# A change to a kernel

A Trainium2 kernel in raw Bass. Each change is traced through the code before it is run; then its result is given, and at the end why.

## The inputs

From the reference program:

~~~python
D_MODEL = 1024
BATCH = 1
SEQ = 1024
DEPTH = 1
HEAD_DIM = 64
N_SWA_HEADS = 8
N_SWA_KV = 2
WINDOW = 128
BLOCK = 128
N_DSA_HEADS = 4
N_IDX_HEADS = 4
IDX_DIM = 64
TOPK_MAX = 256
N_MEM_HEADS = 4
MEM_LEN = 256
N_BRANCH = 3
D_FF = 4 * D_MODEL
ROPE_THETA = 10000.0
EPS = 1e-6
SWA_WIDTH = N_SWA_HEADS * HEAD_DIM
SWA_KV_WIDTH = N_SWA_KV * HEAD_DIM
DSA_WIDTH = N_DSA_HEADS * HEAD_DIM
MEM_WIDTH = N_MEM_HEADS * HEAD_DIM
IN_SPLITS = (SWA_WIDTH, SWA_KV_WIDTH, SWA_KV_WIDTH,
             DSA_WIDTH, HEAD_DIM, HEAD_DIM,
             N_IDX_HEADS * IDX_DIM, IDX_DIM, N_IDX_HEADS,
             MEM_WIDTH, N_BRANCH * D_MODEL)
D_IN = sum(IN_SPLITS)
D_MIX = D_MODEL
D_MLSTM = D_MIX // 2
D_POOL = D_MIX - D_MLSTM
N_MLSTM_HEADS = 4
HEAD_DIM_2 = D_MLSTM // N_MLSTM_HEADS
POOL_WINDOWS = (2, 4, 8, 16)
N_POOL_GROUPS = len(POOL_WINDOWS)
POOL_GROUP_DIM = D_POOL // N_POOL_GROUPS
N_DIRS = 2
N_GATE_COLS = N_DIRS * 2 * N_MLSTM_HEADS
D_FF_2 = 4 * D_MODEL
CHUNK = 128
def setup_inputs(seed=0):
    out = dict(first_inputs(seed))
    for name, value in second_inputs(seed + 1).items():
        if name != "x":
            out[name + "_2"] = value
    return out
def setup_inputs(seed=0):
    import zlib
    import numpy as np
    out = dict(_drawn_inputs(seed))
    spreads = {}
    factors = {'g_mix': 5.251,
     'b_gate': 8.0,
     'sinks': 33.816,
     'g_mem': 8.0,
     'g_mlp': 2.777,
     'b_igate_2': 41.58,
     'g_head_2': 5.01}
    for name, (base, spread) in spreads.items():
        noise = np.random.default_rng([zlib.crc32(name.encode()), seed]).standard_normal(out[name].shape)
        drawn = base * np.exp(spread * noise) if base else spread * noise
        out[name] = __import__('jax').numpy.asarray(drawn.astype(out[name].dtype))
    for name, factor in factors.items():
        out[name] = (out[name] * factor).astype(out[name].dtype)
    return out
~~~

## The kernel

This version passes the check below. Parts that the changes do not touch are left out, as marked.

~~~python
import numpy as np
import concourse.bass as bass
from concourse import mybir
from collections import namedtuple
from contextlib import ExitStack
def build(nc, a, out):
    f32, f32r, i32 = mybir.dt.float32, mybir.dt.float32r, mybir.dt.int32
    ALU = mybir.AluOpType
    ACT = mybir.ActivationFunctionType
    AX = mybir.AxisListType
    ds = bass.ds
    P = 128
    S, D = 1024, 1024
# ... lines 14 to 27 left out
    gates_d = nc.dram_tensor("gates_scratch", (3 * D, S), f32).ap()
# ... lines 29 to 36 left out
    yh_d = nc.dram_tensor("yb_hi_scratch", (512, S), f32).ap()
    yl_d = nc.dram_tensor("yb_lo_scratch", (512, S), f32).ap()
    ctx = ExitStack()
    with ctx:
        BASE = (nc.sbuf_base + 31) // 32 * 32
        def at(name, shape, dt, offset):
            return nc.alloc_sbuf_tensor_at(name, shape, dt, offset=BASE + offset)
        CH = 8 * 512 * 4
        W = [(at(f"w{i}_hi", [P, 8, 512], f32r, 2 * i * CH),
              at(f"w{i}_lo", [P, 8, 512], f32r, (2 * i + 1) * CH)) for i in range(2)]
        NRAW = 4
        RAW0 = 4 * CH
        raw = at("w_raw", [P, NRAW, 512], f32, RAW0)
        SLOT0 = RAW0 + NRAW * 2048
        SLOT = 32768
        s0, s1, s2, s3 = [SLOT0 + i * SLOT for i in range(4)]
        MISC = SLOT0 + 4 * SLOT
        nc.alloc_sbuf_tensor("arena", [P, MISC + 8000 + BASE - nc.sbuf_base], mybir.dt.uint8)
        def act_pair(name, o):
            return (at(name + "_hi", [P, 8, HALF], f32r, o), at(name + "_lo", [P, 8, HALF], f32r, o + SLOT // 2))
        mcur = [MISC]
        def misc(name, shape, dt=f32):
            n = 4
            for v in shape[1:]:
                n *= v
            t = at(name, shape, dt, mcur[0])
            mcur[0] += (n + 31) // 32 * 32
            assert mcur[0] <= MISC + 8000, name
            return t
        ident = misc("ident", [P, P])
        cols = misc("cols", [P, P])
        ss = misc("ss", [P, 10])
        rst = misc("rst", [P, 3, 10])
        posT = misc("posT", [P, NT])
        sink_in = misc("sink_in", [P, 8])
        sink = misc("sink", [P, 8])
        mx = misc("mx", [P, 2, 4])
        nm = misc("nm", [P, 2, 4])
# ... lines 75 to 80 stand in the diff
        cand = misc("cand", [P, 6], i32)
        cnt = misc("cnt", [P, 6])
        tie = misc("tie", [P, 6])
        drop = misc("drop", [P, 6], i32)
        izero = misc("izero", [P, 1], i32)
        zero = misc("zero", [P, 1])
        one = misc("one", [P, 1])
        amod = misc("amod", [P, 16])
        gbias = misc("gbias", [8, 2])
        mpc = misc("mpc", [8, 17])
        hss = misc("hss", [P, 3, 32])
        nd = misc("nd", [P, 2, 4])
        smask = misc("smask", [P, 256])
        rowv = misc("rowv", [P, D])
        c_gmix, c_gmem, c_bgate, c_gmlp, c_gmix2, c_gffn2, c_ghead, c_pool, c_c = \
            0, 8, 16, 40, 48, 56, 64, 68, 72
        c_ada = 80
        NV = 128
        hT = [act_pair("hT0", s0), act_pair("hT1", s1)]
        xin = at("xin", [P, NT, D], f32, s2)
        q_sT = at("q_sT", [P, 4, S], f32, s2)
        k_sT = at("k_sT", [P, 2, S], f32, s2 + 16384)
        q_mT = at("q_mT", [P, 2, 4, 512], f32, 2 * CH)[:, :, :, 256:512].rearrange("p c k q -> p (c k) q")
        q_iT = [at(f"q_iT{h}", [P, S], f32r, s2 + 4096 * h if h < 3 else s3 + 10240) for h in range(4)]
        k_iT = [at("k_iT_hi", [P, S], f32r, mcur[0] - 4096), at("k_iT_lo", [P, S], f32r, s3)]
        q_dT = at("q_dT", [P, 2, S], f32, s2 + 24576)
        v_s = at("v_s", [P, NT, P], f32, s3)
        k_dT = at("k_dT", [P, S], f32, s3 + 4096)
        v_d = at("v_d", [P, NT, HD], f32, s3 + 8192)
        k_mT = at("k_mT", [P, 2, MEM], f32, s3 + 10240)
        v_m = at("v_m", [P, 2, MEM], f32, s3 + 12288)
        cosT = at("cosT", [P, NT, HD], f32, s3 + 14336)
        sinT = at("sinT", [P, NT, HD], f32, s3 + 16384)
        t3 = s3 + 18432
        ra, rb, qr = [[at(f"rope_{n}{i}", [P, 512], f32, t3 + 7168 * i + 2048 * j) for i in range(2)]
                      for j, n in enumerate("abq")]
        kd = [at(f"rope_k{i}", [P, 256], f32, t3 + 7168 * i + 6144) for i in range(2)]
        pr = at("probs", [P, 3, 4, 256], f32, t3)
# ... lines 119 to 135 left out
        gearly = [at(f"gstage_early{i}", [P, 512], f32, t3 + 6144 + 2048 * i) for i in range(2)]
# ... lines 137 to 193 left out
        Nx = at("Nx", [P, 2, 4, P + 1], f32, s1 + 24864)
        kn = [at(f"kn{c}", [P, 512], f32, (s2 if c < 4 else s3 + 16384) + 2048 * (c % 4)) for c in range(8)]
        Ew = at("Ew", [P, 2, 512], f32, s3 + 24576)
        ROWV = mcur[0] - 4096
        anti = at("anti", [P, P], f32, ROWV)
        dmask = at("dmask", [P, 2, P], f32, s3 + 4608)
        qc = at("qcols", [P, 3, 8, 8], f32, ROWV + 512)
        bc = at("bcast", [P, 8, 17], f32, ROWV + 1280)
        ec = at("ecols", [P, 4, 8, 8], f32, ROWV + 1824)
        sg = at("sg", [P, 2, 512], f32, s1 + 16544)
        yv = at("yv", [P, 2, 512], f32, s1 + 20640)
        yT = [act_pair("yT0", s2), act_pair("yT1", s3)]
        bank = [ctx.enter_context(nc.psum_tensor(f"bank{i}", [P, 512], f32)) for i in range(8)]
        XB = bank[4:]
        bit_f = XB[3][:, 0:32]
        bit_i, keep = [XB[3][:, o:o + n].bitcast(i32) for o, n in ((32, 32), (64, 6))]
        def sem(name):
            return ctx.enter_context(nc.semaphore(name))
        w_in = [sem(f"w_in{i}") for i in range(NRAW)]
        w_hi, w_lo = sem("w_hi"), sem("w_lo")
        group_done, group_free = sem("group_done"), sem("group_free")
        vec_in, mem_in, mask_made, ident_made, ifr_made = [sem(n) for n in
            ("vec_in", "mem_in", "mask_made", "ident_made", "ifr_made")]
        x_in = [sem(f"x_in{i}") for i in range(4)]
        n_ss, n_v, n_sq, n_xn, n_tr, n_hi, n_lo = [sem("norm_" + n) for n in
            ("sums", "inv", "sqrt", "xn", "tr", "hi", "lo")]
        pos_f, cols_tr, cols_ok = sem("pos_f"), sem("cols_tr"), sem("cols_ok")
        tab_r, tab_s = sem("tab_r"), sem("tab_s")
        r_ab, r_q, r_tr, r_ev, qm_mm, qm_ev = [sem(n) for n in ("rope_ab", "rope_q", "rope_tr", "rope_ev", "qm_mm", "qm_ev")]
        at_sc, at_s, at_mx, at_ex, at_p, at_tr, at_pt, at_pv, at_oh, at_ol = [sem("at_" + n) for n in
            ("sc", "s", "mx", "ex", "p", "tr", "pt", "pv", "oh", "ol")]
        at_od = [sem("at_od0"), sem("at_od1")]
        tk_cand, tk_sign = sem("topk_candidate"), sem("topk_signs")
        chain = sem("chain")
        r_lo = sem("rope_lo")
        is_sc, is_r, is_s = sem("isc_scores"), sem("isc_relu"), sem("isc_sum")
        g_out = [sem("gate_out0"), sem("gate_out1")]
# ... lines 231 to 236 stand in the diff
        n_mod, n_mod2 = sem("norm_mod"), sem("norm_mod_odd")
        so_out = [sem("so_out0"), sem("so_out1")]
        wp_in, p_in, p_mix, p_mm, p_hi, p_lo, p_out = [sem("pool_" + n) for n in
            ("w", "in", "mix", "mm", "hi", "lo", "out")]
        gb_in, c_made, vx_one, l_g2, l_rev, l_tr, l_rows, l_e, l_l, l_mp, l_colt, l_colj, l_col, l_ec, l_ce = [
            sem("lstm_" + n) for n in ("gb", "const", "one", "g2", "rev", "tr", "rows", "e", "l", "mp", "colt", "colj",
                                       "col", "ec", "ce")]
        m_s, m_e, m_x, m_vw, m_sw, m_p1, m_p2, m_nf, m_h, m_p3, m_c = [sem("rec_" + n) for n in
            ("s", "e", "x", "vw", "sw", "p1", "p2", "nf", "h", "p3", "c")]
        m_nx, m_nd = sem("rec_nx"), sem("rec_nd")
        rows_out, eb_in = sem("rows_out"), [sem(f"eb_in{i}") for i in range(4)]
        k_tr, k_n = sem("keys_tr"), sem("keys_n")
        y_sq, y_v, y_rt, y_n, y_tr, y_v2, y_hi, y_lo = [sem("y_" + n) for n in
            ("sq", "v", "rt", "n", "tr", "v2", "hi", "lo")]
        yb_in, x2_in = [[sem(f"{n}{i}") for i in range(2)] for n in ("yb_in", "x2_in")]
        y_sg = [sem("y_sg0"), sem("y_sg1")]
        gt_x, mod_out = sem("gt_x"), sem("mod_out")
        out_done = sem("out_done")
        st_in, st_m, st_s, st_hi, st_lo = [sem("st_in0"), sem("st_in1")], sem("st_m"), sem("st_s"), sem("st_hi"), sem("st_lo")
        X_LOADS = 16
        lo_in, la_in, l_part = x_in, [sem(f"late_rest{i}") for i in range(3)], sem("local_part")
        xs_in, x_add = [sem("xs_in0"), sem("xs_in1")], sem("x_add")
        Late = namedtuple("Late", "sem base")
        u_in, ho_c, ho_s = [Late(xs_in[0], 80), Late(xs_in[1], 48)], [Late(s, 384) for s in g_out], [Late(s, 64) for s in st_in]
        a_in = [Late(la_in[0], 48), Late(la_in[1], 48), Late(la_in[2], 32), Late(o_in, 128)]
        b_in = [Late(s, 48) for s in x_in]
        xr_out, xr_in = Late(vec_in, 192), Late(mem_in, 16)
        w_s, wq_hi, wq_lo, made, c_add, c_rl, c_sq = [Late(s, 24) for s in (at_sc, at_s, at_mx, at_ex, at_pv, at_oh, at_ol)]
        sn = [Late(s, 24) for s in (at_p, at_tr, at_pt)]
        h_s, f_tr, h_f, h_hi, h_lo, ht_d, ht_p = [Late(s, 24) for s in (r_ab, r_q, r_tr, r_ev, is_sc, is_r, is_s)]
        a_hi, a_lo, b_hi, b_lo, b_s = [Late(s, 32) for s in (tk_cand, tk_sign, d_s, d_ex, d_p)]
        st_done, bk_done = Late(d_tr, 48), Late(d_pt, 48)
        ev, f_r, f_gt = Late(d_sc, 16), Late(d_pv, 16), Late(gt_x, 16)
        w1 = a["w_in"][0]
        def kpieces(w, col, width):
            return [w[k * P:(k + 1) * P, col:col + width] for k in range(8)]
        def wide(w, row, tiles=4):
# ... lines 274 to 277 left out
        GG, GP, GO = 28, 76, 124
        HELD = 40
        def gate_tile(n):
            return (n // 2, n % 2) if n < 40 else (20 + n % 4, (n - 40) // 4)
        def gate_bank(n):
            return 3 if n >= HELD else n % 4
        SLICES = [(n, k) for n in range(HELD, 48) for k in (0, 2, 4, 6)]
        AHEAD = (4, 8, 12, 16, 20, 22, 24, 28, 32)
        BEHIND = (6, 10, 14, 17, 20, 23, 26, 29, 32)
        GATE_AT = {0: 40, 1: 41, 2: 42, 3: 43, 4: 44, 6: 45, 7: 46, 8: 47}
# ... lines 288 to 296 left out
        gstage = [at(f"gstage{i}", [P, 512], f32, mcur[0] - 4096 + 2048 * i) for i in range(2)]
# ... lines 298 to 355 left out
        def sum_bank(p, j):
            return bank[(0 if p in CHAIN_X else 4) + j]
# ... lines 358 to 366 left out
        def _(sp):
# ... lines 368 to 374 left out
            for j in range(4):
# ... lines 376 to 378 left out
                for name, row, n in (("g_mix", c_gmix, 8), ("g_mem", c_gmem, 8), ("b_gate", c_bgate, 24),
# ... lines 380 to 404 left out
            sp.wait_ge(group_done, GG + 44)
# ... lines 406 to 411 left out
            for b in range(2):
                sp.wait_ge(g_out[b], 16 * 24)
            for n in range(8):
# ... lines 415 to 420 left out
                sp.dma_start(stage[n % 2][:, :, :], gates_d[:, 0:HALF]
                             .rearrange("(b k p) q -> p b k q", b=3, p=P)[:, :, n, :]).then_inc(st_in[n % 2], 16)
            sp.wait_ge(group_done, GP + 24)
            def local_gate(j):
                if j >= 4:
                    sp.wait_ge(l_part, j - 3)
                sp.dma_start(late[:, 2 + j % 4, :], gates_d[j * P:(j + 1) * P, HALF:S]).then_inc(lo_in[j % 4], 16)
            def other_gates(j):
# ... lines 429 to 432 left out
                sp.dma_start(late[:, 2 * (j % 3):2 * (j % 3) + 2, :], gates_d[:, HALF:S]
# ... lines 434 to 797 left out
        def _(act):
# ... lines 799 to 814 left out
            def norm_hi(n0, groups):
                for n, (dst, gain, w) in enumerate(groups):
                    act.wait_ge(n_tr, n0 + n + 1)
                    A_(dst, XB[(n0 + n) % 4][:, 0:w], ACT.Copy, scale=cols[:, gain:gain + 1]).then_inc(n_hi, 1)
# ... lines 819 to 829 left out
            for g in range(4):
                act.wait_ge(group_done, g + 1)
                A_(k_mT[:, g, :] if g < 2 else v_m[:, g - 2, :], bank[g % 4][:, 0:256], ACT.Copy).then_inc(group_free, 1)
            act.wait_ge(tab_r, 1)
            A_(sinT[:, :, 0:32], red[:, :, :], ACT.Sin).then_inc(tab_s, 1)
            A_(ang[:, :, :], red[:, :, :], ACT.Sin, scale=0.5).then_inc(tab_s, 1)
            def rope_evac(r, kind, t):
# ... lines 837 to 839 left out
                if kind == 0:
                    A_(q_sT[:, :, ts], x, ACT.Copy, scale=0.125).then_inc(r_ev, 1)
                elif kind == 1:
                    A_(k_sT[:, :, ts], x[:, 0:2, :], ACT.Copy)
                    A_(q_dT[:, :, ts], x[:, 2:4, :], ACT.Copy, scale=0.125).then_inc(r_ev, 1)
# ... lines 845 to 850 left out
            def att_exp(u):
# ... lines 852 to 854 left out
                for i in range(4):
                    A_(pr[:, u % 3, i, 0:nk], pr[:, u % 3, i, 0:nk], ACT.Exp, bias=nm[:, u % 2, i:i + 1],
                       accum_out=rs[:, u % 2, i:i + 1])
                if kind == "swa":
                    l = A_(es[:, u % 2, :], es[:, u % 2, :], ACT.Exp)
                else:
                    l = A_(es[:, u % 2, :], nm[:, u % 2, :], ACT.Copy, scale=0.0)
# ... lines 862 to 867 left out
                nkc = 1 if kind == "swa" and b == 0 else 2
                for kc in range(nkc):
                    l = A_(pt[u % 2][:, kc, :], XB[2 + kc][:, :], ACT.Copy)
                l.then_inc(at_pt, 1)
            def att_oh(u):
                act.wait_ge(at_pv, u + 1)
                if u >= 2:
                    act.wait_ge(at_od[u % 2], 32 * (u // 2))
                A_(oh[u % 2][:, :], bank[2 + u % 2][:, 0:256], ACT.Copy).then_inc(at_oh, 1)
            def attend(u0, u1):
                for u in range(u0, u1 + 2):
                    if u < u1:
                        att_exp(u)
                    if u0 <= u - 1 < u1:
                        att_pt(u - 1)
                    if u0 <= u - 2:
                        att_oh(u - 2)
                    if u1 == NSWA and u % 4 == 1 and u > 1:
                        n = u // 4 - 1
                        act.wait_ge(qm_mm, n + 1)
                        A_(q_mT[:, 4 * (n // 2) + 2 * (n % 2):4 * (n // 2) + 2 * (n % 2) + 2, :],
                           XB[n % 2][:, :].rearrange("p (k q) -> p k q", q=256), ACT.Copy, scale=0.125).then_inc(qm_ev, 1)
            for r in range(16):
                if r == 0:
                    split_hi(C_KVQ, 0, 4)
                if r == 8:
                    split_hi(C_QM, 1, 12)
                rope_evac(r, r // 8, r % 8)
            attend(0, NSWA)
            split_hi(C_IDX, 0, 20)
            attend(NSWA, NSWA + 8)
            for r in range(16, 24):
                rope_evac(r, 3, r % 8)
                split_hi(C_GATE, 1, None, [r - 16])
            A_(cact[:, :], cols[:, c_c:c_c + 8], ACT.Exp, scale=-1.0).then_inc(ada_e, 1)
            def gate_out(n):
                q, r, (f, h) = n // 8, n % 2, gate_tile(n)
                o = (gstage if 16 <= n < HELD else gearly)[r]
# ... lines 906 to 919 stand in the diff
                act.wait_ge(is_sc, u + 1)
                for j in range((n + 511) // 512):
                    x = XB[2 * (u % 2) + j][:, 0:min(512, n - 512 * j)]
                    l = A_(x, x, ACT.Relu)
                l.then_inc(is_r, 1)
                if u % 4 == 0 and u:
                    gate_out(u // 4 - 1)
            gate_out(5)
            def sign_counts(k):
                act.wait_ge(tk_cand, k + 1)
                for b in SHARED:
                    l = A_(signs[b % 2][:, :], isc[b][:, :], ACT.Sign, bias=cand[:, b - 2:b - 1].bitcast(f32), scale=-1.0,
                           accum_out=cnt[:, b - 2:b - 1])
                l.then_inc(tk_sign, 1)
            def negated(b):
                act.wait_ge(sel_done, b - 1)
                n = (b + 1) * P
                A_(isc[b][:, 0:n], isc[b][:, 0:n], ACT.Copy, scale=-BIG).then_inc(sel_neg, 1)
            def dsa_exp(u):
                b, h = DSA[u]
                n, c = (b + 1) * P, slice(u % 4, u % 4 + 1)
                act.wait_ge(d_mx, u // 2 + 1)
                A_(pd[u % 4][:, 0:n], pd[u % 4][:, 0:n], ACT.Exp, bias=nm[:, 0, c], accum_out=rs[:, 0, c]).then_inc(d_ex, 1)
            def dsa_pt(u):
                b, h = DSA[u]
                for j in range(b // 4 + 1):
                    i = SLOT_OF[u, j]
                    m = min(4, b + 1 - 4 * j)
                    act.wait_ge(d_tr, i + 1)
                    if i >= 6:
                        act.wait_ge(d_pv, SLOTS[i - 6][0] // 2 + 1)
                    A_(ptd[i % 6][:, 0:m * P], bank[turn_bank(i)][:, 0:m * P], ACT.Copy).then_inc(d_pt, 1)
            for k in range(32):
                sign_counts(k)
                for n in range(6 + 3 * k // 4, 6 + 3 * (k + 1) // 4):
                    gate_out(n)
            for n in range(30, HELD):
                gate_out(n)
                if n >= 34:
                    negated(n - 32)
            act.wait_ge(g_out[0], 16 * 20)
            act.wait_ge(g_out[1], 16 * 20)
            for v in range(18):
                if v < 16:
                    dsa_exp(2 * v)
                    dsa_exp(2 * v + 1)
# ... lines 966 to 971 stand in the diff
                    split_hi(C_PD, 0, GP, range(0, 4) if v == 10 else range(4, 8))
                if v >= 3 and v % 2 == 1:
                    b = (v - 3) // 2
                    if b % 4 == 0:
                        act.wait_ge(group_done, GP if b else GG + 44)
                    act.wait_ge(d_pv, 2 * b + 2)
                    A_(oT[b // 4][0][:, 4:6, (b % 4) * P:(b % 4 + 1) * P],
                       bank[2][:, 0:256].rearrange("p (c q) -> p c q", q=P), ACT.Copy).then_inc(d_oh, 1)
            for n in range(16):
                h, j = n // 8, n % 8
                if n == 8:
                    act.wait_ge(group_done, GP + 28)
                    split_hi(C_OUT, 1, None, range(4))
                    act.wait_ge(group_done, GP + 32)
                    split_hi(C_OUT, 1, None, range(4, 8))
                act.wait_ge(st_s, 2 * n + 2)
                A_(mT[h][0][:, j, :], late[:, 2 * (j % 3), :] if h else stage[n % 2][:, 0, :], ACT.Copy).then_inc(st_hi, 1)
            split_hi(C_OUT + 1, 0, GO)
            def unit_hi(k, p, u):
                if p in (1, 2, 4):
                    act.wait_ge(u_in[u % 2].sem, u_in[u % 2].base + 16 * (8 * k + u // 2 + 1))
                else:
                    act.wait_ge(w_s.sem, w_s.base + 64 * k + 4 * u + SUM_AT[p])
                if u:
                    act.wait_ge(made.sem, made.base + NP * k + AT[p, u - 1])
                A_(wq[p][0][:, :, :], unit_operand(p, u), ACT.Copy).then_inc(wq_hi.sem, 1)
            def first_unit_hi(k, used):
                act.wait_ge(group_done, used)
                for p, u in SEQ:
                    if u == 0:
                        unit_hi(k, p, 0)
            first_unit_hi(0, GO + 8)
            def row_sum(j, t, junk):
                act.wait_ge(n_ss, 10 + 4 * j + t % 4)
                A_(junk[:, :], xs[:, t, :], ACT.Square, accum_out=ss[:, t:t + 1]).then_inc(n_ss, 1)
            def roots(j, h):
                act.wait_ge(n_v, 3 + j)
                A_(rst[:, 0, 4 * h:4 * h + 4], rst[:, 1, 4 * h:4 * h + 4], ACT.Sqrt).then_inc(n_sq, 1)
            def stats(j, h, junk, ready):
# ... lines 1011 to 1014 left out
            def ff_setup(k):
                def full(n):
# ... lines 1017 to 1019 left out
                    if k:
                        l = A_(o, x, ACT.Identity, scale=amod[:, 8 + i:9 + i], bias=modc[:, 24 + i:25 + i])
                    else:
                        l = A_(o, x, ACT.Copy, scale=cols[:, c_gmlp + i:c_gmlp + i + 1])
# ... lines 1024 to 1041 left out
            def part_kept(k, u, i):
# ... lines 1043 to 1048 left out
                A_(snap_of(u, i), bank[u % 2][:, :], ACT.Copy).then_inc(sn[i].sem, 1)
            def squared(k, u, i):
                x = stage_of(u)[:, i, :]
                if i == T_A12:
# ... lines 1053 to 1056 left out
                    A_(x, bank[u % 2][:, :], ACT.Relu).then_inc(c_rl.sem, 1)
# ... lines 1058 to 1119 left out
            def norm_mod_hi(n0, m0, a0, b0, tiles):
                for n in tiles:
# ... lines 1122 to 1125 left out
                    else:
                        act.wait_ge(n_tr, n0 + n + 1)
                        A_(x, x, ACT.Identity, scale=amod[:, a0 + k:a0 + k + 1], bias=modc[:, b0 + k:b0 + k + 1])\
# ... lines 1129 to 1140 left out
            def value_out(t):
                g = V_AT[t]
                act.wait_ge(group_done, g + 1)
                A_(vx[:, t, :, 0:P], bank[g % 4][:, :].rearrange("p (h e) -> p h e", e=P), ACT.Copy).then_inc(group_free, 1)
            def gates_out(n):
                g = G_AT[n]
                act.wait_ge(group_done, g + 1)
                A_(grow[:, 256 * n:256 * n + 256], bank[g % 4][0:16, 0:256], ACT.Copy).then_inc(group_free, 1)
# ... lines 1149 to 1160 left out
            for n in range(8):
# ... lines 1162 to 1165 left out
                A_(ogst[n % 2][:, :], bank[n % 4][:, :], ACT.Sigmoid).then_inc(group_free, 1)
                act.wait_ge(group_free, g + 1)
                act.dma_start(so_d[(n // 2) * P:(n // 2 + 1) * P, (n % 2) * 512:(n % 2 + 1) * 512], ogst[n % 2][:, :])\
                    .then_inc(so_out[n % 2], 16)
                if n == 3:
                    act.wait_ge(l_rows, 1)
                    A_(rtmp0[:, :], rtmp0[:, :], ACT.Exp).then_inc(l_e, 1)
                    act.wait_ge(l_e, 1)
                    A_(rtmp0[:, :], rtmp0[:, :], ACT.Ln, bias=1.0).then_inc(l_l, 1)
            split_hi(C_K, 1, GU)
            def query_out(n):
                act.wait_ge(group_done, GQ + n + 1)
                A_(qhT[:, n // 2, (n % 2) * 512:(n % 2 + 1) * 512], bank[n % 4][:, :], ACT.Copy, scale=qscale)\
                    .then_inc(group_free, 1)
            act.wait_ge(vx_one, 1)
            for g in range(4):
                for h in range(2):
# ... lines 1183 to 1185 left out
                    A_(up[:, 8 + 512 * h:520 + 512 * h], bank[h][:, :], ACT.Copy).then_inc(group_free, 1)
                act.wait_ge(group_free, GU + 4 * g + 2)
# ... lines 1188 to 1194 left out
                for h in range(2):
                    act.wait_ge(group_done, GU + 4 * g + 2 + h + 1)
                    A_(khT[:, g, h * 512:(h + 1) * 512], bank[2 + h][:, :], ACT.Copy).then_inc(group_free, 1)
                if g == 0:
                    act.wait_ge(l_ce, 1)
                    A_(ec[:, :, :, :], ec[:, :, :, :], ACT.Exp).then_inc(l_ec, 1)
                for h in range(2):
# ... lines 1202 to 1209 left out
                    A_(x, x, ACT.Copy, scale=cols[:, c_pool + g:c_pool + g + 1]).then_inc(p_hi, 1)
# ... lines 1211 to 1219 left out
            def weights(m):
                s_, d = MU[m]
                act.wait_ge(m_e, m + 1)
                for h in range(4):
                    x = Ew[:, d, h * P:(h + 1) * P]
                    l = A_(x, x, ACT.Exp, bias=qc[:, 0, s_, 4 * d + h:4 * d + h + 1])
# ... lines 1226 to 1236 left out
            def first_sum(m):
# ... lines 1238 to 1240 left out
                for h in range(4):
                    l = A_(hsum[c // 4][:, c % 4, h * P:(h + 1) * P], Nx[:, d, h, 0:P], ACT.Copy, scale=nd[:, d, h:h + 1])
                l.then_inc(m_h, 1)
            weights(0)
            for m, (s_, d) in enumerate(MU):
# ... lines 1246 to 1250 left out
                for j in range(2):
                    l = A_(Nx[:, d, 2 * j:2 * j + 2, :], bank[2 + j][:, 0:258].rearrange("p (h e) -> p h e", h=2), ACT.Copy)
# ... lines 1253 to 1270 left out
            for t in range(4, 8):
                A_(xs[:, t, :], xs[:, t, :], ACT.Copy, scale=rst[:, 0, t:t + 1]).then_inc(n_mod, 1)
        @block.vector
        def _(dve):
            tt, tsc, stt = nc.vector.tensor_tensor, nc.vector.tensor_scalar, nc.vector.scalar_tensor_tensor
            count = [0]
            def link(ins):
                count[0] += 1
                ins.then_inc(chain, 1)
                dve.wait_ge(chain, count[0])
# ... lines 1281 to 1287 left out
            def norm_rstd(lo, hi, k):
                v, r, s = rst[:, 2, lo:hi], rst[:, 1, lo:hi], rst[:, 0, lo:hi]
                link(tsc(v, ss[:, lo:hi], 1.0 / D, EPS, ALU.mult, ALU.add))
                nc.vector.reciprocal(r, v).then_inc(n_v, 1)
# ... lines 1292 to 1296 left out
            def norm_lo(n0, groups):
                for n, (hi, lo, gain, w) in enumerate(groups):
                    dve.wait_ge(n_hi, n0 + n + 1)
                    stt(lo, XB[(n0 + n) % 4][:, 0:w], cols[:, gain:gain + 1], hi.bitcast(f32), ALU.mult,
# ... lines 1301 to 1307 left out
            nc.vector.tensor_copy(cols[:, 0:NV], XB[0][:, 0:NV])
# ... lines 1309 to 1335 left out
            def rope_products(r, g, kind, t):
# ... lines 1337 to 1340 left out
                ps = bank[g % 4]
# ... lines 1342 to 1352 left out
                dve.sem_inc(group_free, 1)
            ttr = nc.vector.tensor_tensor_reduce
            def att_scores(u):
# ... lines 1356 to 1360 left out
                for i in range(4):
                    x = (bank if kind == "swa" or u % 2 else XB)[i // 2][:, (i % 2) * nk:(i % 2 + 1) * nk]
# ... lines 1363 to 1372 left out
            def att_norm(u):
# ... lines 1374 to 1377 left out
                link(nc.vector.reciprocal(rs[:, u % 2, :], rs[:, u % 2, :]))
# ... lines 1379 to 1381 left out
            def att_lo(u):
                dve.wait_ge(at_oh, u + 1)
                tt(ol[u % 2][:, :], bank[2 + u % 2][:, 0:256], oh[u % 2][:, :].bitcast(f32), ALU.subtract).then_inc(at_ol, 1)
# ... lines 1385 to 1410 left out
                    q = q_iT[h][64:128, ts]
                    l = tt(q, XB[2 + t % 2][64:128, h * P:(h + 1) * P], q.bitcast(f32), ALU.subtract)
                l.then_inc(r_lo, 1)
            for r in range(16, 24):
                rope_products(r, 4 + r, 3, r % 8)
                if r > 17:
                    index_lo(r - 18)
                    split_lo(C_GATE, 1, [r - 18])
            for t in (6, 7):
                index_lo(t)
                split_lo(C_GATE, 1, [t])
            dve.wait_ge(r_tr, 24)
            nc.vector.memset(isc[6][:, 7 * P:8 * P], -3.0e38)
            for u, (b, h) in enumerate(ISC):
                n = (b + 1) * P
                dve.wait_ge(is_r, u + 1)
                for j in range((n + 511) // 512):
                    w = min(512, n - 512 * j)
                    x, o = XB[2 * (u % 2) + j][:, 0:w], isc[b][:, 512 * j:512 * j + w]
                    if h == 0:
                        l = tsc(o, x, wi[:, b, 0:1], None, ALU.mult)
                    else:
                        l = stt(o, x, wi[:, b, h:h + 1], o, ALU.mult, ALU.add)
                l.then_inc(is_s, 1)
                dve.wait_ge(is_s, u + 1)
                if h == 3:
                    link(tt(isc[b][:, n - P:n], isc[b][:, n - P:n], smask[:, P:2 * P], ALU.add))
            def count_from(bits, op, blocks):
                for b in blocks:
                    n = (b + 1) * P
                    count[0] += 1
                    tsc(cmpj[:, 0:n], isc[b][:, 0:n], bits[:, b - 2:b - 1].bitcast(f32), None, op, ALU.add,
                        accum_out=cnt[:, b - 2:b - 1]).then_inc(chain, 1)
                    dve.wait_ge(chain, count[0])
            dve.wait_ge(ada_e, 1)
            link(tsc(cact[:, :], cact[:, :], 1.0, None, ALU.add))
            link(nc.vector.reciprocal(cact[:, :], cact[:, :]))
            link(tt(cact[:, :], cact[:, :], cols[:, c_c:c_c + 8], ALU.mult))
# ... lines 1449 to 1454 stand in the diff
            dve.wait_ge(tk_sign, 1)
            link(tsc(thr[:, 0:4], cnt[:, 0:4], TOPK - 0.5, -1.0, ALU.is_lt, ALU.mult))
            link(tsc(thr[:, 4:6], cnt[:, 4:6], SIGNS, -1.0, ALU.is_gt, ALU.mult))
            for j in range(31):
                l = nc.vector.memset(bit_f[:, j:j + 1], float(2 ** (30 - j)))
            link(l)
            link(nc.vector.tensor_copy(bit_i[:, 0:31], bit_f[:, 0:31]))
            link(tt(cand[:, :], thr[:, :], bit_i[:, 0:1].broadcast_to([P, 6]), ALU.bitwise_xor))
            dve.sem_inc(tk_cand, 1)
            for j in range(31):
                for b in range(2, 6):
                    count[0] += 1
                    tsc(cmpj[:, 0:(b + 1) * P], isc[b][:, :], cand[:, b - 2:b - 1].bitcast(f32), None, ALU.is_ge,
                        ALU.add, accum_out=cnt[:, b - 2:b - 1]).then_inc(chain, 1)
                    dve.wait_ge(chain, count[0])
                    if b == 2:
                        nxt = bit_i[:, j + 1:j + 2] if j < 30 else izero[:, 0:1]
                        count[0] += 1
                        tt(keep[:, :], cand[:, :], nxt.broadcast_to([P, 6]), ALU.bitwise_xor).then_inc(chain, 1)
                link(stt(drop[:, 0:4], cnt[:, 0:4], TOPK - 0.5, bit_f[:, j:j + 1].broadcast_to([P, 4]), ALU.is_lt, ALU.mult))
                dve.wait_ge(tk_sign, j + 2)
                link(stt(drop[:, 4:6], cnt[:, 4:6], SIGNS, bit_f[:, j:j + 1].broadcast_to([P, 2]), ALU.is_gt, ALU.mult))
                last = thr if j == 30 else cand
                link(tt(last[:, :], keep[:, :], drop[:, :], ALU.bitwise_xor))
                if j < 30:
                    dve.sem_inc(tk_cand, 1)
            count_from(thr, ALU.is_gt, range(2, NT))
            for i in range(2):
                dve.wait_ge(g_out[i], 16 * 8)
            above, more, less = tie[:, 0:2], tie[:, 2:4], tie[:, 4:6]
            for i, b in enumerate(SHARED):
                n, t_ = (b + 1) * P, thr[:, 4 + i:5 + i].bitcast(f32)
                link(tsc(rel[:, 0:n], isc[b][:, 0:n], t_, 3.0e38, ALU.is_le, ALU.mult))
                link(ttr(rel[:, 0:n], isc[b][:, 0:n], rel[:, 0:n], 1.0, 3.0e38, ALU.add, ALU.min, above[:, i:i + 1]))
            link(tsc(more, cnt[:, 4:6], TOPK - 0.5, None, ALU.is_ge))
            link(tsc(less, cnt[:, 4:6], TOPK - 0.5, None, ALU.is_lt))
            t_ = thr[:, 4:6].bitcast(f32)
            link(tt(above, above, more, ALU.mult))
# ... lines 1493 to 1511 left out
                pieces = [slice(j, min(j + 512, n)) for j in range(0, n, 512)]
                for j, w in enumerate(pieces):
                    for e in range(2):
                        u = 2 * v + e
                        if e == 1 and j == 0 and v >= 2:
                            dve.wait_ge(d_tr, SLOT_OF[u - 4, DSA[u - 4][0] // 4] + 1)
                        X, x = score_bank(v, e, j)[:, 0:w.stop - w.start], pd[u % 4]
                        c = slice(u % 4, u % 4 + 1)
                        last = j == len(pieces) - 1
                        if b < 2:
                            if b == 1:
                                nc.vector.tensor_copy(x[:, 0:P], X[:, 0:P])
                            tt(x[:, n - P:n], X[:, n - P:n], smask[:, P:2 * P], ALU.add).then_inc(d_s, 1)
                        else:
                            l = ttr(x[:, w], X, isc[b][:, w], 1.0, -3.0e38 if j == 0 else mx[:, 1, c], ALU.add, ALU.max,
                                    mx[:, 0 if last else 1, c])
                            if last:
                                l.then_inc(d_s, 1)
                            else:
                                count[0] += 1
                                l.then_inc(chain, 1)
                    if not last:
                        dve.wait_ge(chain, count[0])
                dve.wait_ge(d_s, 2 * v + 2)
                if b < 2:
                    for e in range(2):
                        u = 2 * v + e
                        l = nc.vector.tensor_reduce(out=mx[:, 0, u % 4:u % 4 + 1], in_=pd[u % 4][:, 0:n], axis=AX.X, op=ALU.max)
                    link(l)
                c = slice(2 * v % 4, 2 * v % 4 + 2)
                tsc(nm[:, 0, c], mx[:, 0, c], -1.0, None, ALU.mult).then_inc(d_mx, 1)
            def dsa_normalized(v):
                n = (v // 2 + 1) * P
                c = slice(2 * v % 4, 2 * v % 4 + 2)
                dve.wait_ge(d_ex, 2 * v + 2)
                link(nc.vector.reciprocal(rs[:, 0, c], rs[:, 0, c]))
                for u in (2 * v, 2 * v + 1):
# ... lines 1549 to 1559 stand in the diff
                    q = slice((b % 4) * P, (b % 4 + 1) * P)
                    tt(oT[b // 4][1][:, 4:6, q], bank[2][:, 0:256].rearrange("p (c q) -> p c q", q=P),
                       oT[b // 4][0][:, 4:6, q].bitcast(f32), ALU.subtract).then_inc(d_ol, 1)
            def merged_lo(n):
                h, j = n // 8, n % 8
                G = late[:, 2 * (j % 3), :] if h else stage[n % 2][:, 0, :]
                dve.wait_ge(st_hi, n + 1)
                tt(mT[h][1][:, j, :], G, mT[h][0][:, j, :].bitcast(f32), ALU.subtract).then_inc(st_lo, 1)
            def gated(o, gate, g):
                dve.wait_ge(group_done, g + 1)
                tt(o, gate, XB[g % 4][:, :], ALU.mult).then_inc(group_free, 1)
            for n in range(8):
                G = stage[n % 2]
                dve.wait_ge(st_in[n % 2], 16 * (n // 2 + 1))
                for i in range(3):
                    gated(G[:, i, :], G[:, i, :], GP + 3 * n + i)
                dve.wait_ge(group_free, GP + 3 * n + 3)
                dve.sem_inc(st_m, 1)
                merged_lo(n)
            for j in range(8):
                dve.wait_ge(lo_in[j % 4], X_LOADS + 16 * (j // 4 + 1))
                gated(lpart[:, j, :], late[:, 2 + j % 4, :], GP + 24 + j)
                dve.wait_ge(group_free, GP + 25 + j)
                dve.sem_inc(l_part, 1)
                if j == 4:
                    dve.wait_ge(w_lo, 8 * (C_PD + 1))
                if j >= 4:
                    split_lo(C_OUT, 1, (j - 4,))
            for j in range(8):
                dve.wait_ge(la_in[j % 3], 16 * (j // 3 + 1))
                i, n = 2 * (j % 3), 8 + j
                for e in range(2):
                    G = late[:, i + e, :]
                    gated(G, G, GP + 32 + 2 * j + e)
                dve.wait_ge(group_free, GP + 33 + 2 * j)
                tt(late[:, i, :], lpart[:, j, :], late[:, i, :], ALU.add).then_inc(st_s, 1)
                dve.wait_ge(group_free, GP + 34 + 2 * j)
                dve.wait_ge(st_s, 2 * n + 1)
# ... lines 1598 to 1616 left out
            for c in range(2):
# ... lines 1618 to 1621 left out
                for t in range(NT):
# ... lines 1623 to 1629 left out
                    tt(x, x, bank[g % 4][:, :], ALU.add).then_inc(group_free, 1)
                    if c == 1:
                        dve.wait_ge(group_free, g + 1)
# ... lines 1633 to 1638 left out
            def hidden_added(k, u, i):
# ... lines 1640 to 1647 left out
                tt(x, bank[b][:, :], snap_of(u, j), ALU.add).then_inc(c_add.sem, 1)
# ... lines 1649 to 1710 left out
            def ff(k, beside):
# ... lines 1712 to 1727 left out
                if k == 0:
                    dve.wait_ge(ada_mm, 12)
                    tt(modc[:, :], bank[4][:, 0:48], cols[:, c_ada:c_ada + 48], ALU.add).then_inc(ada_ok, 1)
                    dve.wait_ge(ada_ok, 1)
                    for i, (g, sc) in enumerate(((c_gmix2, 8), (c_gffn2, 32))):
                        link(tsc(amod[:, 8 * i:8 * i + 8], modc[:, sc:sc + 8], 1.0, None, ALU.add))
                        link(tt(amod[:, 8 * i:8 * i + 8], amod[:, 8 * i:8 * i + 8], cols[:, g:g + 8], ALU.mult))
# ... lines 1735 to 1873 left out
            def weighted(m):
# ... lines 1875 to 1877 left out
                tt(Ew[:, d, :], Ew[:, d, :], bank[m % 2][:, :], ALU.mult).then_inc(m_sw, 1)
            masked(0)
            weighted(0)
            for m, (s_, d) in enumerate(MU):
# ... lines 1882 to 1884 left out
                if m < 14:
# ... lines 1886 to 1889 left out
                    for h in range(4):
                        l = stt(Cx[:, d, h, :], Cx[:, d, h, :], ec[:, 3, s_, 4 * d + h:4 * d + h + 1],
                                bank[6 + h // 2][:, (h % 2) * 129:(h % 2 + 1) * 129], ALU.mult, ALU.add)
# ... lines 1893 to 1901 left out
                for h in range(4):
                    l = stt(Nx[:, d, h, :], bank[4 + h // 2][:, (h % 2) * 129:(h % 2 + 1) * 129],
# ... lines 1904 to 1908 left out
                if s_ < 4:
                    nc.vector.reciprocal(nd[:, d, :], nd[:, d, :]).then_inc(m_nd, 1)
                    continue
                link(nc.vector.reciprocal(nd[:, d, :], nd[:, d, :]))
# ... lines 1913 to 1919 left out
            nc.vector.reciprocal(r_, v_).then_inc(y_v, 1)
# ... lines 1921 to 1928 left out
            for n in range(8):
# ... lines 1930 to 1933 left out
                stt(yv[:, n % 2, :], XB[n % 4][:, :], cols[:, c_ghead + n % 4:c_ghead + n % 4 + 1], sg[:, n % 2, :],
# ... lines 1935 to 1939 left out
            for c in range(2):
                if c == 1:
                    first_unit_lo(1)
                for t in range(NT):
# ... lines 1944 to 1947 left out
                    x, b = xs[:, t, 512 * c:512 * c + 512], bank[g % 4][:, :]
# ... lines 1949 to 1952 left out
                    dve.sem_inc(group_free, 1)
# ... lines 1954 to 1968 left out
        def _(pe):
# ... lines 1970 to 1977 left out
            def group(g, b, width, pairs, rows=P):
                if not (isinstance(g, int) and g < 4):
                    pe.wait_ge(group_free, g - 3)
                product(bank[b][0:rows, 0:width], pairs).then_inc(group_done, 1)
# ... lines 1982 to 2034 left out
            def att_scores(u):
# ... lines 2036 to 2041 left out
                for i in range(4):
# ... lines 2043 to 2048 left out
                    l = mm((bank if kind == "swa" or u % 2 else XB)[par][:, (i // 2) * nk:(i // 2 + 1) * nk], l_, r_, start=True, stop=True)
# ... lines 2050 to 2061 left out
            def att_out(u):
# ... lines 2063 to 2067 left out
                for par in range(2):
                    o = bank[2 + u % 2][64 * par:64 * par + 64, :]
# ... lines 2070 to 2115 left out
            pe.wait_ge(group_free, 20)
# ... lines 2117 to 2121 left out
            def gate_steps(n, k0, k1):
                par, (f, h), o = (C_GATE + n // 8) % 2, gate_tile(n), bank[gate_bank(n)]
                fs = slice(f % 4 * P, (f % 4 + 1) * P)
                if k0 == 0:
                    pe.wait_ge(group_free, GG + (n if n >= HELD else n - 3))
# ... lines 2127 to 2159 left out
            for n in range(6, HELD):
# ... lines 2161 to 2176 left out
            def dsa_transposes(u):
                b, h = DSA[u]
                pe.wait_ge(d_p, u + 1)
                for j in range(b + 1):
                    i = SLOT_OF[u, j // 4]
                    if j % 4 == 0 and i == RING3 + 2:
                        pe.wait_ge(group_free, GP)
                    elif j % 4 == 0 and i >= 2:
                        pe.wait_ge(d_pt, i - (1 if i < RING3 + 2 else 2))
                    l = nc.tensor.transpose(bank[turn_bank(i)][:, (j % 4) * P:(j % 4 + 1) * P],
# ... lines 2187 to 2189 left out
            def dsa_out(v):
# ... lines 2191 to 2194 left out
                for j in range(b + 1):
                    for e in range(2):
                        i = SLOT_OF[2 * v + e, j // 4]
                        l = mm(bank[2][64 * e:64 * e + 64, p * P:(p + 1) * P], v_d[:, j, :],
# ... lines 2199 to 2212 left out
            for v in range(18):
# ... lines 2214 to 2218 left out
                if v == 1:
                    pe.wait_ge(group_free, GG + HELD)
# ... lines 2221 to 2257 left out
            def modulation(n):
                pe.wait_ge(ada_s, 8 * n + 8)
                for e in range(4):
                    l = mm(bank[4][:, 4 * n + e:4 * n + e + 1], adac[:, e * P:(e + 1) * P], one[:, :], start=True, stop=True)
                l.then_inc(ada_mm, 1)
            def ff(k, x0, g1):
# ... lines 2264 to 2272 left out
                pe.wait_ge(group_free, g1)
                if k == 0:
                    pe.wait_ge(h_f.sem, h_f.base + 16)
                for m, (p, u) in enumerate(SEQ):
# ... lines 2277 to 2287 left out
                    o = bank[{2: 2, 5: 3, 3: 3}.get(p, u % 2)][:, :]
# ... lines 2289 to 2362 left out
            def behind_o(n):
                if n == 0:
                    pe.wait_ge(group_free, GOO)
# ... lines 2366 to 2419 left out
            pe.wait_ge(group_free, GO2)
            pe.wait_ge(l_ec, 1)
            def scores(m):
# ... lines 2423 to 2426 left out
                for h in range(4):
                    l = mm(bank[m % 2][:, h * P:(h + 1) * P], khT[:, h, c * P:(c + 1) * P], qhT[:, h, c * P:(c + 1) * P],
# ... lines 2429 to 2433 left out
            for m, (s_, d) in enumerate(MU):
                c = 7 * d + s_ * (1 - 2 * d)
                if m < 14:
# ... lines 2437 to 2439 left out
                    for h in range(4):
                        l = mm(bank[6 + h // 2][:, (h % 2) * 129:(h % 2 + 1) * 129], kn[c][:, h * P:(h + 1) * P],
# ... lines 2442 to 2448 left out
                for h in range(4):
                    l = mm(bank[4 + h // 2][:, (h % 2) * 129:(h % 2 + 1) * 129], qhT[:, h, c * P:(c + 1) * P],
# ... lines 2451 to 2455 left out
                for h in range(4):
                    l = mm(bank[2 + h // 2][:, (h % 2) * 129:(h % 2 + 1) * 129], Ew[:, d, h * P:(h + 1) * P],
# ... lines 2458 to 2491 left out
~~~

## The check

Each version is built for the chip and then run in the instruction-level simulator with its race detector on. The run must end, and the outputs must be finite and agree with the reference within bounds. A version can fail by a data race, a semaphore race, a deadlock, NaN or inf, wrong values, a read of memory that it has not written, or a refusal by the build. The simulator fills memory that was never written with NaN and refuses most reads of bytes that still belong to an earlier tile. The race detector takes semaphore waits and drains, with what follows from them, as order. Queue order serves between TensorE's matmuls and transposes, except in the row-tile case below; on another engine it does not order a compute instruction's write after an earlier compute instruction's read, whatever the distance. It also counts as data races, when nothing orders them, two engines on one PSUM bank and 32-partition quadrant, reads included; two matmuls from different row tiles of one tiling mode into one bank and quadrant; and two Pool instructions in which different Q7 cores both read or both write the same 16 partitions, the cores being counted from each operand's start partition. A wait on an engine's compute instruction covers its earlier compute instructions. Most reads of SBUF or PSUM bytes last written under another tensor's name are refused, padding included.

## Change 1, to the kernel above

~~~diff
--- before.py
+++ after.py
@@ -75,6 +75,7 @@
         rs = misc("rs", [P, 2, 4])
         es = misc("es", [P, 2, 4])
         wi = misc("wi", [P, NT, 4])
+        nbg = misc("neg_gate_bias", [P, 4])
         modc = misc("modc", [P, 48])
         cact = misc("cact", [P, 8])
         thr = misc("thr", [P, 6], i32)
@@ -231,6 +232,7 @@
         d_sc, d_s, d_mx, d_ex, d_p, d_tr, d_pt, d_pv, d_oh, d_ol = [sem("dsa_" + n) for n in
             ("sc", "s", "mx", "ex", "p", "tr", "pt", "pv", "oh", "ol")]
         sel_done, sel_neg = sem("sel_done"), sem("sel_neg")
+        g_one = sem("held_gate")
         ada_in, ada_s, ada_mm, ada_e, ada_ok = [sem("ada_in0"), sem("ada_in1")], sem("ada_sum"), sem("ada_mm"), sem("ada_e"), sem("ada_ok")
         o_in = sem("o_in")
         row_in, x_gain, x_kept = sem("row_in"), sem("x_gain"), sem("x_kept")
@@ -906,14 +908,24 @@
                 act.wait_ge(group_done, GG + n + 1)
                 if n >= 2:
                     act.wait_ge(g_out[r], 16 * (n // 2))
-                A_(o[:, :], bank[gate_bank(n)][:, :], ACT.Sigmoid, bias=cols[:, c_bgate + f:c_bgate + f + 1])\
-                    .then_inc(group_free, 1)
-                act.wait_ge(group_free, GG + n + 1)
-                act.dma_start(gates_d[f * P:(f + 1) * P, h * 512:(h + 1) * 512], o[:, :]).then_inc(g_out[r], 16)
+                if n >= HELD:
+                    A_(o[:, :], bank[gate_bank(n)][:, :], ACT.Exp, scale=-1.0, bias=nbg[:, f - 20:f - 19])\
+                        .then_inc(group_free, 1)
+                else:
+                    A_(o[:, :], bank[n % 4][:, :], ACT.Sigmoid, bias=cols[:, c_bgate + f:c_bgate + f + 1])\
+                        .then_inc(group_free, 1)
+                    gate_store(n)
                 if n % 8 < 6:
                     split_hi(C_GATE + 1 + q, (C_GATE + 1 + q) % 2, None, [n % 8 + 2])
                 elif n % 8 == 7 and q < 5:
                     split_hi(C_GATE + 2 + q, (C_GATE + 2 + q) % 2, None, range(2))
+            def gate_store(n):
+                r, (f, h) = n % 2, gate_tile(n)
+                o = (gstage if 16 <= n < HELD else gearly)[r]
+                act.wait_ge(group_free, GG + n + 1)
+                if n >= HELD:
+                    act.wait_ge(g_one, n - HELD + 1)
+                act.dma_start(gates_d[f * P:(f + 1) * P, h * 512:(h + 1) * 512], o[:, :]).then_inc(g_out[r], 16)
             split_hi(C_GATE + 1, 0, None, range(2))
             for u, (b, h) in enumerate(ISC):
                 n = (b + 1) * P
@@ -966,6 +978,8 @@
                 if 1 <= v < 17:
                     dsa_pt(2 * v - 2)
                     dsa_pt(2 * v - 1)
+                if v - 2 in GATE_AT:
+                    gate_store(GATE_AT[v - 2])
                 if v in GATE_AT:
                     gate_out(GATE_AT[v])
                 if v in (10, 12):
@@ -1449,6 +1463,7 @@
             link(nc.vector.memset(one[:, :], 1.0))
             link(nc.vector.memset(izero[:, :], 0))
             link(nc.vector.memset(cand[:, :], 0))
+            link(tsc(nbg[:, :], cols[:, c_bgate + 20:c_bgate + 24], -1.0, None, ALU.mult))
             dve.sem_inc(tk_cand, 1)
             SIGNS = D - 2 * TOPK + 1.5
             count_from(cand, ALU.is_ge, range(2, 6))
@@ -1549,11 +1564,18 @@
                     tsc(pd[u % 4][:, 0:n], pd[u % 4][:, 0:n], rs[:, 0, u % 4:u % 4 + 1], None, ALU.mult).then_inc(d_p, 1)
             for b in range(2, NT):
                 select(b)
+            def held_gate(n):
+                o = gearly[n % 2][:, :]
+                dve.wait_ge(group_free, GG + n + 1)
+                link(tsc(o, o, 1.0, None, ALU.add))
+                nc.vector.reciprocal(o, o).then_inc(g_one, 1)
             for v in range(19):
                 if v < 16:
                     dsa_masked(v)
                 if 1 <= v < 17:
                     dsa_normalized(v - 1)
+                if v - 1 in GATE_AT:
+                    held_gate(GATE_AT[v - 1])
                 if v >= 4 and v % 2 == 0:
                     b = (v - 4) // 2
                     dve.wait_ge(d_oh, b + 1)
~~~

### Trace

1. Hunks in order.
 - Hunk 1: `nbg = misc("neg_gate_bias", [P, 4])`. It adds one 32-byte step to `mcur`, so every later misc tensor and every `mcur[0] - 4096` alias moves.
 - Hunk 2: one new semaphore, `g_one`.
 - Hunk 3: `gate_out(n)` for n >= 40 becomes `Exp` with `scale=-1.0` and bias `nbg`, with no store. The store becomes `gate_store(n)`, which for n >= 40 also waits on `g_one`.
 - Hunk 4: `gate_store(GATE_AT[v-2])` in the ACT v loop, before `gate_out`.
 - Hunk 5: DVE fills `nbg` before the first `tk_cand` increment.
 - Hunk 6: DVE `held_gate(n)` one iteration after `gate_out`; it adds 1 and takes the reciprocal in `gearly[n % 2]`.

2. Space, in bytes. ident 512, cols 512, ss 64, rst 128, then posT, sink_in, sink, mx, nm, rs, es at 32 each: 1440. wi 128: 1568. modc 192, cact 32, thr 32: 1824. cand, cnt, tie, drop, izero, zero, one at 32 each: 2048. amod 64, gbias 32, mpc 96, hss 384, nd 32: 2656. smask 1024 and rowv 4096: 7776. With `nbg` the total is 7808, under the asserted 8000. The arena is sized by the constant 8000, so its end does not move. Aliases at `mcur[0] - 4096` still cover exactly rowv: `k_iT_hi` takes 4096 bytes, `gstage` 2 x 2048, and `ec` ends at 1824 + 1024 = 2848. No overlap is created.

3. Semaphore count: does one more fit? The printed creations come to about 154, and left-out lines may add some. The Trainium skill's overview gives 256 hardware semaphores per NeuronCore. The builder's own reserve is not printed, and the `Late` reuse hints that semaphores were being saved. Nothing visible shows an overflow, so this remains a residual risk.

4. Operands and arithmetic. `gate_tile(40)` is (20, 0), `gate_tile(43)` is (23, 0), `gate_tile(47)` is (23, 1). So `f-20:f-19` runs over columns 0..3. `nbg` comes from `cols[:, c_bgate+20:c_bgate+24]`, columns 36..39, the last four of the 24 gate-bias columns. ACTIVATE computes func(scale*in + bias), so the result is exp(-(x+b)); adding 1 and taking the reciprocal gives sigmoid(x+b). Could Exp overflow? That needs x+b below about -88. `g_mix` is scaled by 5.25 and `b_gate` by 8, but the base draws are not printed. Ordinary normalised logits of that scale stay well short, and an Inf stored in `gearly` would be needed for a failure. A [P,1] SBUF bias and in-place SBUF DVE work are legal.

5. Who writes `nbg` before ACT reads it? `link(tsc(nbg...))` waits on `chain` before `dve.sem_inc(tk_cand, 1)`. ACT runs `sign_counts(0)` with `act.wait_ge(tk_cand, 1)` long before `gate_out(40)`. The write is complete and ordered.

6. Names: `gate_store` is defined after `gate_out` but before the first call, which is in the ISC loop. For n < 40, `bank[n % 4]` equals `gate_bank(n)`, and the wait and store still precede `split_hi`.

7. Buffer handoff, first trips.
 - n=40, v=0: ACT waits `g_out[0]` >= 320, met by the 20 even stores 0..38. It writes `gearly[0]` and raises `group_free` to GG+41 = 69.
 - DVE at v=1 waits for 69, links the add, then the reciprocal raises `g_one` to 1.
 - ACT at v=2 runs `gate_store(40)`, which waits `g_one` >= 1 and starts the DMA. It then runs `gate_out(42)`, which waits `g_out[0]` >= 336, exactly the 21st even store. Had the order been reversed this would hang; the diff puts the store first.
 - n=41: written at v=1, finished on DVE at v=2, stored at v=3 before `gate_out(43)`, which waits `g_out[1]` >= 336.

8. Middle and last trips. n=44 at v=4 waits for 352, after store 42 at v=4. n=45 at v=6 needs store 43, issued at v=5. n=46 at v=7 needs store 44, from v=6. n=47 at v=8 waits `g_out[1]` >= 368 after store 45 at v=8. Stores 46 and 47 come at v=9 and v=10, inside range(18). DVE does 47 at v=9 and `g_one` reaches 8. Increment order 40..47 matches `n - HELD + 1`. Totals stay 24 stores per parity, which SP awaits as `16 * 24` before reading `gates_d`.

9. Races on `gearly`. ACT write to DVE is ordered by `group_free`, DVE add to reciprocal by `chain`, reciprocal to DMA by `g_one`, and DMA read to next ACT write by `g_out`. DVE's next touch follows that ACT write. `group_free` in this stretch is raised only by ACT, one per gate, so its waits have no alternative incrementer visible.

10. Bank 3. Its reader is still ACT's `gate_out`, which frees it; DVE's new work touches SBUF only. The PE wait `group_free, GP` before ring use of bank 3 still needs gate 47's Exp only.

11. Could DVE's new wait close a cycle? At iteration v+1 DVE waits for ACT's `gate_out` of iteration v, which needs PE's group. `AHEAD` gives 4, 8, 12, 16, 20, 22, 24, 28, 32 slices, completing groups 40..44 at v=0..4, 45 at 6, 46 at 7 and 47 at 8. PE's loop body is left out; with those counts at iteration v, it needs `d_p` from `dsa_normalized(v-1)` and at most `d_ol` of DVE iteration v, both before DVE v+1.
 - ACT iteration v needs `d_mx` from `dsa_masked(v)` and `d_tr` for pair v-1, also earlier.
 - ACT's `gate_store` at v+2 needs DVE iteration v+1, whose `d_ex` wait is met by ACT iteration v.
 - The `d_oh` wait on DVE at even v concerns ACT iteration v-1. No cycle appears.

12. Longer life of `gearly` (s3 + 24576 on): the last store moves from v=8 to v=10. Printed consumers that could reuse the area wait on stores: SP's stage loads follow `g_out` at 16*24. SP's loads after `group_done, GG + 44` could already run before gate 47 in the old code. The left-out layout lines cannot be checked further.

13. Weighing. No certain fault was found. The riskiest new access is the ACT overwrite of `gearly` by `gate_out(n+2)` after the delayed store. It is closed by `act.wait_ge(g_out[r], 16 * (n // 2))` with `gate_store` placed ahead of it. Lesser risks are the semaphore budget, hidden aliases of `gearly`, and Exp overflow. The forecast is that the version will pass.

Verdict before the run: it passes the check (chance of passing: 84 in 100).

### Result

The version passed the check. It also gave the right result on a Trainium2 chip.

## Why change 1 passed

A near version deadlocked:

~~~text
DeadlockException: Deadlock detected!
simulate(): machine quiescent with 49 timeline(s) still parked — deadlock:
  core 0 I-16232: parked on SemWait { wait: SyncWait { sync_type: semaphore, id: 107, ant_name: Some("group_free"), wait_mode: sem_ge_imm, wait_value: Some(71), wait_reg: None }, receive_overhead_ns: 29 }
  core 0 I-2608: parked on SemWait { wait: SyncWait { sync_type: semaphore, id: 104, ant_name: Some("w_hi"), wait_mode: sem_ge_reg, wait_value: None, wait_reg: Some("Poo
~~~

From that version to this one:

~~~diff
--- before.py
+++ after.py
@@ -979,8 +979,8 @@
                     dsa_pt(2 * v - 2)
                     dsa_pt(2 * v - 1)
+                if v - 2 in GATE_AT:
+                    gate_store(GATE_AT[v - 2])
                 if v in GATE_AT:
                     gate_out(GATE_AT[v])
-                if v - 3 in GATE_AT:
-                    gate_store(GATE_AT[v - 3])
                 if v in (10, 12):
                     split_hi(C_PD, 0, GP, range(0, 4) if v == 10 else range(4, 8))
@@ -1575,6 +1575,6 @@
                 if 1 <= v < 17:
                     dsa_normalized(v - 1)
-                if v - 2 in GATE_AT:
-                    held_gate(GATE_AT[v - 2])
+                if v - 1 in GATE_AT:
+                    held_gate(GATE_AT[v - 1])
                 if v >= 4 and v % 2 == 0:
                     b = (v - 4) // 2
~~~

The delicate place is the two-slot `gearly` ring. In `gate_out(n)` the wait `act.wait_ge(g_out[r], 16 * (n // 2))` needs every earlier store of that parity, and those stores now come from `gate_store` on the same ACT stream. At v=2 `gate_out(42)` waits for 336, which is 21 even stores, and the 21st is gate 40. The line `gate_store(GATE_AT[v - 2])` stands ahead of `gate_out`, and `held_gate(GATE_AT[v - 1])` has met its `g_one` wait one DVE iteration earlier.

The near version stored `GATE_AT[v - 3]` after `gate_out`. Store 40 would come at v=3, but ACT stops at v=2 with `g_out[0]` at 320. Gate 42 then never raises `group_free` to 28 + 43 = 71, the value in the message. Instruction I-16232 is not named further. It is likely PE's wait for gate 43, `GG + n`, which equals 71. DVE's `held_gate(42)` waits for the same value, but in the near version it stands at v=4 behind `dsa_normalized(3)`. That call waits for `d_ex` at 8, and ACT, stopped at v=2, has raised `d_ex` only to 6.

The deciding rule comes from the code: a wait on a stream cannot depend on an increment issued only by a later instruction of that stream. The same version was also right on the chip.

The trace in hindsight. Step 7 decided it: it recounts 336 as the 21st even store and says "Had the order been reversed this would hang", which the near version's run bears out for its combined later store and reversed order. Step 11 rests on PE lines left out, including what PE needs from `d_p` and `d_ol`; step 12 rests on unprinted layout lines, and step 4 on input draws not printed. The pass settles the doubts on semaphore budget, cycle, `gearly` aliases and Exp overflow for the tested inputs only; other inputs are not run.

To carry over. When a store is split off and delayed behind another engine's work, count for each ring slot whether the store that the next overwrite waits for is issued earlier on the same stream than that wait.
